# A change to a kernel

A Trainium2 kernel in raw Bass. Each change is traced through the code before it is run; then its result is given, and at the end why.

## The inputs

From the reference program:

~~~python
D_MODEL = 1024
BATCH = 1
SEQ = 256
DEPTH = 1
SB_HEADS = 8
SB_HEAD_DIM = 64
SB_WIDTH = SB_HEADS * SB_HEAD_DIM
SB_BLOCK = 128
POOL_WINDOWS = (2, 4, 8, 16)
POOL_GROUPS = 4
POOL_GROUP_DIM = 64
POOL_WIDTH = POOL_GROUPS * POOL_GROUP_DIM
GM_GROUPS = 4
GM_GROUP_DIM = 64
GM_WIDTH = GM_GROUPS * GM_GROUP_DIM
GM_CHUNK = 128
N_BRANCH = 3
D_FF = 4 * D_MODEL
RMS_EPS = 1e-6
IN_SIZES = (SB_WIDTH, SB_WIDTH, SB_WIDTH, POOL_WIDTH, GM_WIDTH, GM_WIDTH, N_BRANCH * D_MODEL)
D_IN = sum(IN_SIZES)
IN_SPLITS = tuple(int(s) for s in np.cumsum(IN_SIZES)[:-1])
DEPTH_2 = 2
N_MIXERS = 2
N_CONV_LAYERS = (DEPTH_2 + 1) // 2
N_ATTN_LAYERS = DEPTH_2 // 2
N_HEADS = 16
HEAD_DIM = D_MODEL // N_HEADS
MOBA_BLOCK = 256
MOBA_TOP_K = 3
Q_CHUNK = 64
CONV_WIDTH = 31
D_FF_2 = 4 * D_MODEL
N_MOD = 6
EPS = 1e-6
_drawn_inputs = setup_inputs
def setup_inputs(seed=0):
    out = dict(first_inputs(seed))
    for name, value in second_inputs(seed + 1).items():
        if name != "x":
            out[name + "_2"] = value
    return out
def setup_inputs(seed=0):
    import zlib
    import numpy as np
    out = dict(_drawn_inputs(seed))
    spreads = {}
    factors = {'gm_gain': 4.664,
     'b_spatial': 3.01,
     'mix_norm_g_2': 3.805,
     'conv_b_in_2': 8.0,
     'conv_dw_b_2': 8.0,
     'conv_ln_g_2': 4.692,
     'conv_ln_b_2': 8.0,
     'conv_b_out_2': 8.0,
     'attn_q_norm_g_2': 8.0,
     'attn_k_norm_g_2': 8.0}
    for name, (base, spread) in spreads.items():
        noise = np.random.default_rng([zlib.crc32(name.encode()), seed]).standard_normal(out[name].shape)
        drawn = base * np.exp(spread * noise) if base else spread * noise
        out[name] = __import__('jax').numpy.asarray(drawn.astype(out[name].dtype))
    for name, factor in factors.items():
        out[name] = (out[name] * factor).astype(out[name].dtype)
    return out
~~~

## The kernel

This version passes the check below. Parts that the changes do not touch are left out, as marked.

~~~python
from contextlib import ExitStack
import numpy as np
import concourse.bass as bass
from concourse import mybir
ALU = mybir.AluOpType
ACT = mybir.ActivationFunctionType
AX = mybir.AxisListType
F32 = mybir.dt.float32
F32R = mybir.dt.float32r
I32 = mybir.dt.int32
P = 128
SEQ = 256
TT = SEQ // P
D = 1024
# ... lines 15 to 17 left out
EPS = 1e-6
RSQRT_MAGIC = 1597463007.0
HD = 64
# ... lines 21 to 30 left out
U_OUT = 25
U_MLP = (29, 73, 121)
U_CIN, U_COUT = 61, 69
U_QKV, U_WO = 105, 117
N_UNITS = 153
C_ID, C_ONE, C_TRI, C_M01, C_KEEP, C_NEG, C_DIST, C_SEL, C_END = 0, 128, 256, 384, 512, 640, 768, 1152, 1184
PARAMS = {}
# ... lines 38 to 71 left out
def build_kernel(nc, x, w_in, w_pool, pool_scale, gm_gain, w_spatial, b_spatial, w_br_sb, w_br_pool,
# ... lines 73 to 78 left out
    with ctx:
# ... lines 80 to 96 left out
        X = place("X", [P, TT, D])
# ... lines 98 to 104 left out
        stat = place("stat", [P, 352])
# ... lines 106 to 117 left out
        row_a = row_area("row_a", 0, [P, D])
        row_b = row_area("row_b", 4096, [P, D])
        row_c = row_area("row_c", 8192, [P, D])
        junk_act = big("junk_act", 1024, [P, TT, 2, 512])
        junk_dve = big("junk_dve", 9216, [P, 512])
# ... lines 123 to 158 left out
        mid_acc = [hid_area("mid_acc0", 8192, [P, 512]), ada_acc]
# ... lines 160 to 166 left out
        ps = ctx.enter_context(nc.psum_tensor("ps", [P, 8, 512], F32))
# ... lines 168 to 175 left out
        def par(name, j=0, n=1):
            at = PARAMS[name][0] + j
            return pcol[:, at:at + n]
        def sem(name):
            return ctx.enter_context(nc.semaphore(name))
# ... lines 181 to 183 left out
        used = sem("used")
# ... lines 185 to 188 left out
        ada_kept = sem("ada_kept")
# ... lines 190 to 204 left out
        mod_ok = sem("mod_ok")
        x_ver = sem("x_ver")
# ... lines 207 to 213 stand in the diff
        whole_made = sem("whole_made")
        tr_done = sem("tr_done")
        hT_hi = sem("hT_hi")
        hT_lo = sem("hT_lo")
# ... lines 218 to 282 left out
        ss_post = sem("ss_post")
# ... lines 284 to 289 left out
        def split_lo(dve, n, slot, turn=False):
# ... lines 291 to 299 left out
        def dve_step(dve, u, j=None, turn=False):
            if not isinstance(u, int) or u + RING < N_UNITS:
                split_lo(dve, u + RING, slot_of(u, j), turn)
# ... lines 303 to 312 left out
        def unit_w(pe, u, j, act_h, act_l, k0, bank, first, nk=4):
# ... lines 314 to 325 left out
            last.then_inc(used, 1)
        def unit_w_by_k(pe, units, k0, banks, fill, nk=4):
# ... lines 328 to 330 left out
            def products(w, act, k, u, bank, start=False):
                wk = w[:, slot_of(u, None)].rearrange("p (k n) -> p k n", k=nk)[:, k]
                for ct in range(tiles):
                    o = ps[:, bank + ct // 2, (ct % 2) * SEQ:(ct % 2 + 1) * SEQ]
                    last = mm(pe, o, wk[:, ct * P:(ct + 1) * P], act[:, k0 + k], start and ct % 2 == 0)
                return last
            for k in range(nk):
                pe.wait_ge(hT_hi, 8 * fill + k0 + k + 1)
# ... lines 339 to 341 left out
                pe.wait_ge(hT_lo, 8 * fill + k0 + k + 1)
                for u, bank in zip(units, banks):
                    last = products(hi, hTl, k, u, bank)
                    if k == nk - 1:
                        last.then_inc(used, 1)
        def unit_x_by_k(pe, u, k0, outs, fill):
            pe.wait_ge(lo_made, u + 1)
            wh = hi[:, slot_of(u, None)].rearrange("p (k n) -> p k n", k=4)
            wl = lo[:, slot_of(u, None)].rearrange("p (k n) -> p k n", k=4)
            for k in range(4):
                pe.wait_ge(hT_hi, 8 * fill + k0 + k + 1)
                for tt in range(TT):
                    t = slice(tt * P, (tt + 1) * P)
                    mm(pe, outs(tt), hTh[:, k0 + k, t], wh[:, k], k0 == 0 and k == 0)
                    mm(pe, outs(tt), hTh[:, k0 + k, t], wl[:, k])
                pe.wait_ge(hT_lo, 8 * fill + k0 + k + 1)
                for tt in range(TT):
                    last = mm(pe, outs(tt), hTl[:, k0 + k, tt * P:(tt + 1) * P], wh[:, k])
# ... lines 360 to 382 stand in the diff
        def transposes(pe, src, ready):
            for k in range(KT):
                if k % 4 == 0:
                    pe.wait_ge(*ready[k // 4])
                for tt in range(TT):
# ... lines 388 to 396 stand in the diff
            for k in ks:
                o = tr_bank(k, NORM_BANKS[norm])[:, tt * P:(tt + 1) * P]
                last = nc.tensor.transpose(o, X[:, tt, k * P:(k + 1) * P], ident)
# ... lines 400 to 407 stand in the diff
        def merged_act(act, fill, b):
            for k in range(KT):
                act.wait_ge(tr_done, 4 * fill + k // 2 + 1)
                nc.scalar.activation(hTh[:, k], tr_bank(k), ACT.Identity, bias=0.0,
                                     scale=1.0).then_inc(hT_hi, 1)
        def merged_dve(dve, b):
            for k in range(KT):
                if k % 2 == 0:
                    dve.wait_ge(hT_hi, 8 * b + k + 2)
                nc.vector.tensor_tensor(hTl[:, k], tr_bank(k), hTh[:, k].bitcast(F32),
                                        ALU.subtract).then_inc(hT_lo, 1)
        def hT_act(act, norm, bias=None):
            for k in range(KT):
                act.wait_ge(whole_made, 8 * norm + k + 1)
                if bias is None:
                    ins = nc.scalar.activation(hTh[:, k], whole[:, k], ACT.Copy)
                else:
                    ins = nc.scalar.activation(hTh[:, k], whole[:, k], ACT.Identity, bias=bias(k))
                ins.then_inc(hT_hi, 1)
# ... lines 427 to 430 left out
        def hT_dve(dve, norm, b, scale, bias=None):
            bank = ps[:, ROW_BANK[norm], 0:SEQ]
            dve.wait_ge(rstd_row, norm + 1)
            nc.vector.tensor_tensor(whole[:, 0], whole[:, 0], bank, ALU.mult).then_inc(whole_made, 1)
# ... lines 435 to 452 left out
        def link(dve, ins):
            links["dve"] += 1
            ins.then_inc(dve_chain, 1)
            dve.wait_ge(dve_chain, links["dve"])
        def link_act(act, ins):
            links["act"] += 1
            ins.then_inc(act_chain, 1)
            act.wait_ge(act_chain, links["act"])
        def link_pool(pool, ins):
            links["pool"] += 1
            ins.then_inc(pool_chain, 1)
# ... lines 464 to 484 left out
        def halves(t, tt):
            return t[:, tt, 0:512], t[:, tt, 512:D]
        def ss_col(post, c, tt=0, n=1):
            at = 4 * post + 2 * c + tt
            return stat[:, at:at + n]
# ... lines 490 to 525 stand in the diff
                square_x(1, 0)
# ... lines 527 to 565 stand in the diff
            for _ in range(n):
                nc.tensor.matmul(ps[:, bank, 0:P], ones, ident, start=True, stop=True)
        def norm_pe(pe, norm, between=None):
            early, late = range(KT // 2), range(KT // 2, KT)
            if norm == 0:
                pe.wait_ge(x_in, 16)
                for tt in range(TT):
                    if tt:
# ... lines 574 to 595 stand in the diff
            return ps[:, base + 2 * tt + c]
        def y_half(tt, c):
            return halves((y_tmp, sqr)[tt][:].unsqueeze(1), 0)[c]
        def y_ready(eng, which, last, tt, c):
            if c == 0:
                eng.wait_ge(used, last)
            elif tt == 0:
                eng.wait_ge(tile0_done, which + 1)
            else:
                eng.wait_ge(used, last + 1)
        QUARTERS = ((0, 0), (1, 0), (0, 1), (1, 1))
        def post_act(act, which, last):
            nc.scalar.preload_act_table_set(LN_EXP)
            for tt, c in QUARTERS:
                if (tt, c) == (0, 1):
                    act_step(act, last - 1)
                y_ready(act, which, last, tt, c)
# ... lines 613 to 619 stand in the diff
                return nc.vector.tensor_tensor(y_half(tt, c), y_bank(tt, c), row[:, 512 * c:512 * c + 512],
                                               ALU.mult)
            def update(tt, c, done):
# ... lines 623 to 654 stand in the diff
                m = layer * 48 + (2, 5)[i] * 8 + k
                last = nc.tensor.matmul(ps[:, 6 + k // 4, (k % 4) * P:(k % 4 + 1) * P],
# ... lines 657 to 659 left out
        def keep_row(act, layer, i):
            act.wait_ge(row_bc, 2 * layer + i + 1)
            nc.scalar.activation((row_a, row_b)[i][:], pair(6).rearrange("p b n -> p (b n)"),
                                 ACT.Copy).then_inc(row_kept, 1)
        def hid(t, c):
# ... lines 665 to 676 stand in the diff
                unit_w(pe, u + 1, j + 1, hTh, hTl, 4, 4, False)
            def second(par_, u, j, chunk, after=(None, None), final=False):
# ... lines 679 to 697 stand in the diff
                   (lambda: ada_sum(pe, ADA_TAIL[m][0]), (lambda: gate_row(pe, m - 1, 1)) if m else None))
            def last_sum():
# ... lines 700 to 703 left out
        def mlp_act(act, m):
            u0 = U_MLP[m]
# ... lines 706 to 708 left out
            def hi_of(par_, chunk):
                act.wait_ge(sq_done, chunk + 1)
# ... lines 711 to 713 left out
            act.wait_ge(used, u0 + 2)
# ... lines 715 to 717 left out
            def body(u, s, js, chunk):
                for j in js:
                    if j % 4 == 1 and j < len(js) - 1:
                        act.wait_ge(used, u + (j + 1))
                        relu_of(chunk + j // 4)
                    act_step(act, u + j, j=s + j)
                    if j % 4 == 1 and j < len(js) - 1:
                        hi_of(1 - j // 4, chunk + j // 4)
# ... lines 726 to 740 left out
        ADA_MID = [(11, 0, 11), (12, 1, 6)]
        ADA_HEAD = ((2, 0, 8), (13, 1, 7), (22, 1, 10))
# ... lines 743 to 746 left out
        def ada_loop(m, i):
            return [(2 * i + (11 * m + 3 + q), m, 2 * i + q) for q in range(2)]
        def skip(m):
            return len(ADA_MID) if m else 0
        def mid_load(pool, q, h):
            at = 2 * q + h
            _, layer, c = ADA_MID[q]
            pool.wait_ge(ada_step, STEPS_BEFORE_MID + 4 * at - (0 if at else 4))
            src = rows3(ada_w_2[layer])[:, 4 * h:4 * h + 4, c * 512:c * 512 + 512]
            pool.dma_start(ada_raw[:, 0], src).then_inc(mid_landed, 16)
        def ada_load(sp, chunk, h):
            number, layer, c = chunk
# ... lines 759 to 761 left out
        def ada_sum(pe, number, acc=None, bank=6):
            acc = ada_acc if acc is None else acc
            pe.wait_ge(ada_step, number * 8 + 16)
            pe.wait_ge(ada_kept, number + 1)
            for q in range(4):
                last = nc.tensor.matmul(ps[:, bank, q:q + 1], acc[:, q * P:(q + 1) * P],
                                        ones[:, 0:1], start=True, stop=True)
            last.then_inc(ada_cols, 1)
        def ada_unit(dve, number, h, skipped=0):
            dve.wait_ge(ada_landed[h], (number - skipped) * 16 + 16)
            ada_half(dve, number, h, ada_raw[:, h], ada_acc)
        def mid_unit(dve, q, h):
            dve.wait_ge(mid_landed, 16 * (2 * q + h + 1))
            ada_half(dve, ADA_MID[q][0], h, ada_raw[:, 0], mid_acc[q])
        def ada_half(dve, number, h, rows, acc):
            for k in range(4):
                step = number * 8 + (8 + 4 * h + k)
                w, s = rows[:, k], cond[:, 4 * h + k:4 * h + k + 1]
                if h == 0 and k == 0:
                    ins = nc.vector.tensor_scalar(acc[:], w, s, None, ALU.mult)
                else:
                    dve.wait_ge(ada_step, step)
# ... lines 784 to 793 stand in the diff
            dve.wait_ge(ada_cols, number + 1)
            at = bass.ds(c * 4 + 48 * layer, 4)
            nc.vector.tensor_tensor(modT[:, at], ps[:, bank, 0:4], ada_bT[:, at], ALU.add).then_inc(ada_kept, 1)
        def mlp_dve(dve, m):
            u0 = U_MLP[m]
            def lo_of(par_, chunk):
                dve.wait_ge(hid_hi, chunk + 1)
                nc.vector.tensor_tensor(hid(hidl, par_).rearrange("p k n -> p (k n)"), sqr[:],
                                        hid(hidh, par_).rearrange("p k n -> p (k n)").bitcast(F32),
# ... lines 803 to 822 stand in the diff
                if j == 3:
                    ada_unit(dve, ADA_LAST[m][0], 1, skip(m))
                dve_step(dve, u0 + 26 + j)
# ... lines 826 to 833 left out
        def mlp_sp(sp, m, w1, w2, ada_free):
            u0 = U_MLP[m]
            v1, v2 = rows3(w1), rows3(w2)
            def first(n, j, c, h):
# ... lines 838 to 871 left out
        def mod_scale(layer, vec, k):
            return mod_shift(layer, vec + 1, k)
# ... lines 874 to 892 left out
        def row(v, n=D):
# ... lines 894 to 991 left out
        def _(pe):
# ... lines 993 to 1051 left out
            for s in range(12):
# ... lines 1053 to 1069 left out
                if s == 9:
# ... lines 1071 to 1077 left out
                    for g4 in range(4):
                        r = slice(HD * (g4 % 2), HD * (g4 % 2) + HD)
                        for tt in range(TT):
                            at = (g4 // 2) * SEQ + tt * P
# ... lines 1082 to 1094 left out
            def square(first, b, whole=False, between=lambda: None):
                for c in range(2):
                    if c:
                        between()
                    for h in range(2):
                        if c == 0:
                            pe.wait_ge(hT_lo, 8 * b + (8 if whole else 4 * h + 4))
                        unit_x(pe, first + 2 * c + h, None, hTh, hTl, 4 * h,
                               lambda tt, _, c=c: y_bank(tt, c), h == 0, final=c == 1 and h == 1)
            def square_by_rows(first, b):
# ... lines 1105 to 1112 stand in the diff
                    last = nc.tensor.transpose(ps[:, 6, g * P:(g + 1) * P], dwrow[:, g], ident)
                last.then_inc(dw_tr, 1)
            square(U_OUT, 1, between=conv_taps)
# ... lines 1116 to 1154 left out
            for k in range(2):
                last = mm(pe, ps[:, 4, 0:SEQ], ones, cacc[:, k], k == 0)
# ... lines 1157 to 1165 stand in the diff
            moments(2)
            moments(3).then_inc(cs_sum, 1)
            stay_warm(18)
# ... lines 1169 to 1183 left out
            def qk_transposes(src, first):
                pe.wait_ge(qk_n, 1 + first // 4)
                for f in range(4):
                    if first + f >= 2:
                        pe.wait_ge(qk_T, first + f - 1)
                    for k in (2 * f, 2 * f + 1):
                        for tt in range(TT):
                            at = (k % 2) * SEQ + tt * P
# ... lines 1192 to 1201 left out
            qkv(4)
            qk_transposes(Qs, 0)
# ... lines 1204 to 1211 stand in the diff
                        pe.wait_ge(qk_T, 8)
                    if s >= 2:
                        pe.wait_ge(s_arg, 2 * (s - 1))
                    for i in range(2):
                        b, r = 4 + 2 * (s % 2) + i, slice(HD * i, HD * i + HD)
                        mm(pe, ps[:, b, 0:P], qT2[r, s, 0:P], kT2[r, s, 0:P], True)
                        mm(pe, ps[:, b, P:384], qT2[r, s, P:SEQ], kT2[r, s, :]).then_inc(s_z, 1)
# ... lines 1219 to 1234 left out
                if s >= 4:
                    k = s - 4
                    pe.wait_ge(s_pT, k + 1)
                    if k >= 2:
                        pe.wait_ge(hT_lo, 56 + k - 1)
# ... lines 1240 to 1432 left out
        def _(dve):
# ... lines 1434 to 1531 left out
            for c in range(2):
                dve.wait_ge(used, U_BR + c + 1)
# ... lines 1534 to 1537 left out
            dve.wait_ge(used, U_BR + 3)
# ... lines 1539 to 1542 left out
            dve.wait_ge(used, U_BR + 4)
            for c in range(2):
                g = gate[:, 4 + c]
                link(dve, nc.vector.tensor_tensor(g, g, pair(2 * c), ALU.mult))
                dve.wait_ge(two_merged, c + 1)
                nc.vector.tensor_tensor(gate[:, c], gate[:, c], g, ALU.add).then_inc(merged, 1)
# ... lines 1549 to 1556 stand in the diff
            no_tap = CH * (TAPS % 4)
# ... lines 1558 to 1566 stand in the diff
                sc = (layer * 6 + vec + 1) * 8
                g = par("mix_g" if vec == 0 else "mlp_g", 8 * layer, 8)
# ... lines 1569 to 1577 stand in the diff
            mod_hT(2, 3, 0, 0, U_MLP[0] + 31)
            dve.wait_ge(tr_done, 16)
            link(dve, nc.vector.memset(u_pad[:, :, :, 0:PAD], 0.0))
            link(dve, nc.vector.memset(u_pad[:, :, :, PAD + SEQ:], 0.0))
            def glu(c):
                if c >= 2:
                    dve.wait_ge(*taps_in(c - 2))
                for i in range(2):
                    dve.wait_ge(glu_sig, 2 * c + i + 1)
                    nc.vector.scalar_tensor_tensor(
                        out=u_pad[:, c % 2, i, PAD:PAD + SEQ],
                        in0=ps[:, chunk_bank(c), i * SEQ:(i + 1) * SEQ],
                        scalar=par("conv_b_in", 2 * c + i), in1=csg[:, c % 2, i], op0=ALU.add,
                        op1=ALU.mult).then_inc(u_ok, 1)
            for c in range(CHUNKS):
# ... lines 1593 to 1599 stand in the diff
            for k in range(KT):
                if k < 2:
                    nc.vector.tensor_tensor(cacc[:, k], cacc[:, k], cmean[:], ALU.subtract).then_inc(cs_xc, 1)
                else:
                    dve.wait_ge(conv_pe, 2 * (k // 2) + 2)
                    nc.vector.scalar_tensor_tensor(
                        out=cacc[:, k], in0=ps[:, 4 + k // 2, (k % 2) * SEQ:(k % 2 + 1) * SEQ],
# ... lines 1607 to 1612 stand in the diff
                                    ALU.add).then_inc(var_ok, 1)
            dve.wait_ge(var_ok, 1)
# ... lines 1615 to 1626 left out
            for k in range(KT + 2):
                if k < KT:
# ... lines 1629 to 1632 left out
                    nc.vector.scalar_tensor_tensor(out=cxc[:, k], in0=cacc[:, k],
                                                   scalar=par("conv_ln_g", k), in1=crstd[:],
# ... lines 1635 to 1647 stand in the diff
            gated_dve(dve, 3, U_MLP[1] + 31, row_b, lambda k: mod_scale(1, 0, k))
            mod_hT(4, 6, 1, 0, U_MLP[1] + 31)
            for c in range(6):
                for h in range(2):
                    dve_step(dve, U_QKV + 2 * c + h)
                if c < 4:
                    dve.wait_ge(qk_sq, c + 1)
                    nc.vector.tensor_reduce(stat[:, 64 + 16 * c:80 + 16 * c].rearrange("p (t h) -> p t h", t=TT),
                                            qsq[:].rearrange("p t (h d) -> p t h d", d=HD), AX.X,
                                            ALU.add).then_inc(qk_ss, 1)
                if c in (1, 3):
                    dve.wait_ge(qk_ss, c + 1)
                    dve.wait_ge(qk_kept, c + 1)
                    at = 32 * (c // 2)
# ... lines 1662 to 1671 left out
            for s in range(PAIRS + 5):
                if s < PAIRS:
                    if s >= 4:
                        dve.wait_ge(s_tr, s - 3)
                    for i in range(2):
                        dve.wait_ge(s_z, 2 * s + i + 1)
                        slope = float(np.float32(2.0 ** (-8.0 * (2 * s + i + 1) / AT_HEADS))) / SCALE
                        nc.vector.scalar_tensor_tensor(out=aS[:, s % 4, i], in0=dist, scalar=slope,
                                                       in1=ps[:, 4 + 2 * (s % 2) + i, 0:384],
                                                       op0=ALU.mult, op1=ALU.add).then_inc(s_arg, 1)
                    dve.wait_ge(s_arg, 2 * s + 2)
                    for j, c in enumerate(query_tiles):
                        ins = nc.vector.tensor_reduce(s_col(s, 2 * j, 2), aS[:, s % 4, :, c], AX.X, ALU.max)
# ... lines 1685 to 1693 left out
                if s >= 5:
                    k = s - 5
                    dve.wait_ge(hT_hi, 56 + k + 1)
                    nc.vector.tensor_tensor(hTl[:, k], ps[:, k % 2, 0:SEQ], hTh[:, k].bitcast(F32),
                                            ALU.subtract).then_inc(hT_lo, 1)
            for u in range(U_WO, U_WO + 2):
                dve_step(dve, u, turn=u == U_WO)
# ... lines 1701 to 1707 stand in the diff
        @block.gpsimd
        def _(pool):
# ... lines 1710 to 1715 left out
            pool.wait_ge(ada_kept, 2 + 1)
            src = pp
            for g, w in enumerate(WINDOWS):
                dst, at = (pa, pb)[g % 2], w - 1
# ... lines 1720 to 1727 left out
            for c in range(2):
                pool.wait_ge(product_ok, c + 1)
                nc.gpsimd.tensor_tensor(gate[:, c], gate[:, c], gate[:, 2 + c], ALU.add).then_inc(two_merged, 1)
            pool.wait_ge(o_lo, 8)
            pool.dma_start(row_a[:], row(g_mix_post[0])).then_inc(row_a_in, 16)
            pool.dma_start(row_b[:], row(g_ff_post[0])).then_inc(row_b_in, 16)
            pool.dma_start(row_c[:], row(conv_b_out_2[0])).then_inc(row_c_in, 16)
# ... lines 1735 to 1790 left out
~~~

## The check

Each version is built for the chip and then run in the instruction-level simulator with its race detector on. The run must end, and the outputs must be finite and agree with the reference within bounds. A version can fail by a data race, a semaphore race, a deadlock, NaN or inf, wrong values, a read of memory that it has not written, or a refusal by the build. The simulator fills memory that was never written with NaN and refuses most reads of bytes that still belong to an earlier tile. The race detector takes semaphore waits and drains, with what follows from them, as order. Queue order serves between TensorE's matmuls and transposes, except in the row-tile case below; on another engine it does not order a compute instruction's write after an earlier compute instruction's read, whatever the distance. It also counts as data races, when nothing orders them, two engines on one PSUM bank and 32-partition quadrant, reads included; two matmuls from different row tiles of one tiling mode into one bank and quadrant; and two Pool instructions in which different Q7 cores both read or both write the same 16 partitions, the cores being counted from each operand's start partition. A wait on an engine's compute instruction covers its earlier compute instructions. Most reads of SBUF or PSUM bytes last written under another tensor's name are refused, padding included.

## Change 1, to the kernel above

~~~diff
--- before.py
+++ after.py
@@ -207,7 +207,10 @@
         x_half = sem("x_half")
         tile0_done = sem("tile0_done")
         ss_act = sem("ss_act")
-        mean_ok = sem("mean_ok")
+        x_part = sem("x_part")
+        tile1_half = sem("tile1_half")
+        last_square = sem("last_square")
+        first_sums = sem("first_sums")
         guess_ok = sem("guess_ok")
         rstd_ok = sem("rstd_ok")
         rstd_row = sem("rstd_row")
@@ -360,23 +363,30 @@
             last.then_inc(used, 1)
         def mm(pe, o, lhs, rhs, start=False):
             return nc.tensor.matmul(o, lhs, rhs, start=start, stop=False, skip_group_check=True)
-        def unit_x(pe, u, j, act_h, act_l, k0, outs, first, nk=4, cols=512, final=False, need=None):
+        def unit_x(pe, u, j, act_h, act_l, k0, outs, first, nk=4, cols=512, final=False, need=None, tail=None):
             slot = slot_of(u, j)
             pe.wait_ge(lo_made, u + 1)
             wh = hi[:, slot].rearrange("p (k n) -> p k n", k=nk)
             wl = lo[:, slot].rearrange("p (k n) -> p k n", k=nk)
+            def products(o, tt, n, start, need=None):
+                t = slice(tt * P, (tt + 1) * P)
+                for k in range(nk):
+                    if need is not None:
+                        pe.wait_ge(hT_lo, need + k0 + k + 1)
+                    mm(pe, o, act_h[:, k0 + k, t], wh[:, k, n], start and k == 0)
+                    mm(pe, o, act_l[:, k0 + k, t], wh[:, k, n])
+                    last = mm(pe, o, act_h[:, k0 + k, t], wl[:, k, n])
+                return last
+            if tail is not None:
+                products(outs(0, 0), 0, slice(0, cols), first).then_inc(tile0_done, 1)
+                products(outs(1, 0)[:, 0:SEQ], 1, slice(0, SEQ), first).then_inc(tile1_half, 1)
+                products(ps[:, tail, 0:SEQ], 1, slice(SEQ, cols), True).then_inc(used, 1)
+                return
             parts = UNIT // nk // cols
             for tt in range(TT):
-                t = slice(tt * P, (tt + 1) * P)
                 for c in range(parts):
-                    o = outs(tt, c)
-                    n = slice(c * cols, (c + 1) * cols)
-                    for k in range(nk):
-                        if need is not None and tt == 0 and c == 0:
-                            pe.wait_ge(hT_lo, need + k0 + k + 1)
-                        mm(pe, o, act_h[:, k0 + k, t], wh[:, k, n], first and k == 0)
-                        mm(pe, o, act_l[:, k0 + k, t], wh[:, k, n])
-                        last = mm(pe, o, act_h[:, k0 + k, t], wl[:, k, n])
+                    last = products(outs(tt, c), tt, slice(c * cols, (c + 1) * cols), first,
+                                    need if tt == 0 and c == 0 else None)
                 if final and tt == 0:
                     last.then_inc(tile0_done, 1)
             last.then_inc(used, 1)
@@ -388,9 +398,10 @@
                     last = nc.tensor.transpose(tr_bank(k)[:, tt * P:(tt + 1) * P], src(tt, k), ident)
                 if k % 2:
                     last.then_inc(tr_done, 1)
-        NORM_BANKS = ((4, 5, 6, 7), (6, 7, 0, 1), (4, 5, 6, 7), (6, 7, 0, 1), (4, 5, 6, 7), (0, 1, 2, 3))
+        NORM_BANKS = ((4, 5, 6, 7), (6, 7, 0, 1), (4, 5, 6, 7), (6, 7, 0, 1), (4, 6, 7, 2), (0, 1, 2, 6))
         ROW_BANK = (3, 3, 3, 3, 3, 7)
-        WARM_BANK = (2, 2, 2, 2, 2, 6)
+        WARM_BANK = (2, 4, 2, 2, 5, 3)
+        TAIL_BANK = (None, None, 5, 5, 3, 5)
         def tr_bank(k, banks=(4, 5, 6, 7)):
             return ps[:, banks[k // 2], (k % 2) * SEQ:(k % 2 + 1) * SEQ]
         def x_transposes(pe, norm, ks, tt):
@@ -400,8 +411,8 @@
                 if k % 2 and tt == TT - 1:
                     last.then_inc(tr_done, 1)
         def row_of_rstd(pe, norm):
-            pe.wait_ge(rstd_ok, norm + 1)
             for tt in range(TT):
+                pe.wait_ge(rstd_ok, 2 * norm + tt + 1)
                 last = nc.tensor.matmul(ps[:, ROW_BANK[norm], tt * P:(tt + 1) * P],
                                         rstd_col(0, tt).broadcast_to([P, P]), ident, start=True, stop=True)
             last.then_inc(rstd_row, 1)
@@ -490,36 +501,55 @@
         def rstd_col(post, tt=0, n=1):
             at = 8 + 2 * post + tt
             return stat[:, at:at + n]
-        def mean_col(post, tt, n):
-            at = 16 + 2 * post + tt
+        def first_col(post, tt, n=1):
+            at = 32 + 2 * post + tt
             return stat[:, at:at + n]
-        def guess_act(act, root, post, tt, n):
-            act.wait_ge(mean_ok, root + 1)
-            y = rstd_col(post, tt, n)
-            link_act(act, nc.scalar.activation(y, mean_col(post, tt, n), ACT.Ln))
+        PART_SS = stat[:, 36:37]
+        NORM_ROOT, POST_ROOT = (0, 4, 8, 10, 12, 14), (2, 6)
+        SS_BEFORE = (0, 3, 6, 9, 13, 17)
+        def root_act(act, root, post, tt):
+            y = rstd_col(post, tt)
+            act.wait_ge(first_sums, root + tt + 1)
+            link_act(act, nc.scalar.activation(y, ss_col(post, 1, tt), ACT.Ln, bias=first_col(post, tt)))
             nc.scalar.activation(y, y, ACT.Exp, scale=-0.5).then_inc(guess_ok, 1)
-        def mean_dve(dve, post, tt, n):
-            nc.vector.scalar_tensor_tensor(out=mean_col(post, tt, n), in0=ss_col(post, 0, tt, n), scalar=EPS,
-                                           in1=ss_col(post, 1, tt, n), op0=ALU.add,
-                                           op1=ALU.add).then_inc(mean_ok, 1)
-        def newton_dve(dve, root, post, tt, n):
-            y, v, at = rstd_col(post, tt, n), mean_col(post, tt, n), 24 + 2 * post + tt
-            a = stat[:, at:at + n]
-            dve.wait_ge(mean_ok, root + 1)
-            dve.wait_ge(guess_ok, root + 1)
-            link(dve, nc.vector.tensor_tensor(a, y, y, ALU.mult))
-            link(dve, nc.vector.scalar_tensor_tensor(out=a, in0=a, scalar=-0.5, in1=v, op0=ALU.mult,
+        def first_sum_dve(dve, post, tt):
+            nc.vector.tensor_scalar(first_col(post, tt), ss_col(post, 0, tt), EPS, None,
+                                    ALU.add).then_inc(first_sums, 1)
+        def half_col(post, tt):
+            at = 24 + 2 * post + tt
+            return stat[:, at:at + 1]
+        def half_mean_dve(dve, root, post, tt):
+            dve.wait_ge(first_sums, root + tt + 1)
+            link(dve, nc.vector.tensor_scalar(half_col(post, tt), ss_col(post, 1, tt), first_col(post, tt), -0.5,
+                                              ALU.add, ALU.mult))
+        def newton_dve(dve, root, post, tt):
+            y, at = rstd_col(post, tt), 16 + 2 * post + tt
+            a = stat[:, at:at + 1]
+            dve.wait_ge(guess_ok, root + tt + 1)
+            link(dve, nc.vector.scalar_tensor_tensor(out=a, in0=y, scalar=half_col(post, tt), in1=y, op0=ALU.mult,
                                                      op1=ALU.mult))
-            link(dve, nc.vector.scalar_tensor_tensor(out=y, in0=a, scalar=1.5, in1=y, op0=ALU.add,
-                                                     op1=ALU.mult))
-        NORM_ROOT, POST_ROOT = (0, 3, 6, 7, 8, 9), (1, 4)
+            ins = nc.vector.scalar_tensor_tensor(out=y, in0=a, scalar=1.5, in1=y, op0=ALU.add, op1=ALU.mult)
+            if post:
+                link(dve, ins)
+            else:
+                ins.then_inc(rstd_ok, 1)
         def norm_act(act, norm, free, bias=None):
             def square_x(tt, c):
                 nc.scalar.activation(junk_act[:, tt, c], halves(X, tt)[c], ACT.Square,
                                      scale=D ** -0.5, accum_out=ss_col(0, c, tt)).then_inc(ss_act, 1)
+            root = NORM_ROOT[norm]
             if norm == 0:
                 act.wait_ge(x_in, 16)
-            elif norm > 2:
+            if norm <= 2:
+                for tt in range(TT):
+                    for c in range(2 - tt):
+                        if norm:
+                            act.wait_ge((x_half, x_ver)[c], 2 * (norm - 1) + tt + 1)
+                        square_x(tt, c)
+                    if tt == 0:
+                        act.wait_ge(ss_act, SS_BEFORE[norm] + 2)
+                        root_act(act, root, 0, 0)
+            else:
                 nc.scalar.preload_act_table_set(LN_EXP)
                 act.wait_ge(x_half, 2 * norm)
                 square_x(0, 0)
@@ -527,39 +557,49 @@
                 act_step(act, free - 2)
                 act.wait_ge(x_ver, 2 * norm - 1)
                 square_x(0, 1)
-            if norm <= 2:
-                if norm:
-                    act.wait_ge(x_half, 2 * norm - 1)
-                square_x(0, 0)
-                if norm:
-                    act.wait_ge(x_ver, 2 * norm - 1)
-                square_x(0, 1)
-                if norm:
-                    act.wait_ge(x_half, 2 * norm)
-                square_x(1, 0)
-            guess_act(act, NORM_ROOT[norm], 0, 0, TT)
+                act.wait_ge(ss_act, SS_BEFORE[norm] + 3)
+                root_act(act, root, 0, 0)
+                act.wait_ge(x_part, norm - 2)
+                nc.scalar.activation(junk_act[:, 1, 1, 0:SEQ], X[:, 1, 512:768], ACT.Square,
+                                     scale=D ** -0.5, accum_out=PART_SS).then_inc(ss_act, 1)
+            act.wait_ge(last_square, norm + 1)
+            root_act(act, root, 0, 1)
             if free:
                 act_step(act, free - 1)
             else:
                 split_hi(act, 0, 0)
             hT_act(act, norm, bias)
-        def square_last(dve):
-            x = halves(X, 1)[1]
-            link(dve, nc.vector.scalar_tensor_tensor(out=junk_dve[:], in0=x, scalar=1.0 / D, in1=x,
-                                                     op0=ALU.mult, op1=ALU.mult,
-                                                     accum_out=ss_col(0, 1, 1)))
-        def norm_dve(dve, norm, scale=None):
+        def square_last(dve, n):
+            x = X[:, 1, D - n:D]
+            nc.vector.scalar_tensor_tensor(out=junk_dve[:, 0:n], in0=x, scalar=1.0 / D, in1=x, op0=ALU.mult,
+                                           op1=ALU.mult, accum_out=ss_col(0, 1, 1)).then_inc(last_square, 1)
+        def norm_dve(dve, norm, scale=None, between=lambda: None):
+            root = NORM_ROOT[norm]
             if norm == 0:
                 dve.wait_ge(x_in, 16)
+            if norm <= 2:
+                if norm:
+                    dve.wait_ge(x_ver, 2 * norm)
+                for tt in range(TT):
+                    dve.wait_ge(ss_act, SS_BEFORE[norm] + (1, 3)[tt])
+                    first_sum_dve(dve, 0, tt)
+                    if tt == 0:
+                        square_last(dve, 512)
             else:
+                dve.wait_ge(ss_act, SS_BEFORE[norm] + 4)
+                dve.wait_ge(first_sums, root + 1)
+                nc.vector.scalar_tensor_tensor(out=first_col(0, 1), in0=ss_col(0, 0, 1), scalar=EPS,
+                                               in1=PART_SS, op0=ALU.add, op1=ALU.add).then_inc(first_sums, 1)
                 dve.wait_ge(x_ver, 2 * norm)
-            square_last(dve)
-            dve.wait_ge(ss_act, 3 * norm + 3)
-            mean_dve(dve, 0, 0, TT)
+                square_last(dve, SEQ)
+            half_mean_dve(dve, root, 0, 0)
+            dve.wait_ge(last_square, norm + 1)
+            half_mean_dve(dve, root, 0, 1)
             if norm:
                 first_scaled(dve, norm, scale)
-            newton_dve(dve, NORM_ROOT[norm], 0, 0, TT)
-            dve_inc(rstd_ok)
+            newton_dve(dve, root, 0, 0)
+            between()
+            newton_dve(dve, root, 0, 1)
         def dve_inc(s, n=1):
             nc.vector.sem_inc(s, n)
         def stay_warm(n, bank=7):
@@ -574,22 +614,27 @@
                         between()
                     x_transposes(pe, norm, range(KT), tt)
             elif norm <= 2:
-                stay_warm(6, bank=5)
+                if norm == 1:
+                    ada_sum(pe, ADA_HEAD[0][0], bank=5)
+                stay_warm((2, 6)[norm - 1], bank=4)
                 for tt in range(TT):
                     if tt:
-                        stay_warm(4, bank=5 if norm == 1 else 2)
+                        stay_warm(5, bank=4 if norm == 1 else 2)
                     pe.wait_ge(x_half, 2 * (norm - 1) + tt + 1)
                     x_transposes(pe, norm, early, tt)
                     pe.wait_ge(x_ver, 2 * (norm - 1) + tt + 1)
                     x_transposes(pe, norm, late, tt)
-                stay_warm(4, bank=5 if norm == 1 else 2)
+                stay_warm(6, bank=4 if norm == 1 else 2)
             else:
                 if norm == 4:
                     pe.wait_ge(row_kept, 2)
                 for ks, done in ((early, x_half), (late, x_ver)):
                     for tt in range(TT):
+                        if norm == 3 and done is x_ver and tt:
+                            ada_sum(pe, ADA_HEAD[1][0], bank=4)
                         pe.wait_ge(done, 2 * (norm - 1) + tt + 1)
                         x_transposes(pe, norm, ks, tt)
+                stay_warm(2 if norm == 3 else 4, bank=WARM_BANK[norm])
             row_of_rstd(pe, norm)
             stay_warm(5 if norm else 2, bank=WARM_BANK[norm])
         def y_bank(tt, c, base=0):
@@ -613,7 +658,8 @@
                 nc.scalar.activation(junk_act[:, tt, c], y_bank(tt, c), ACT.Square,
                                      scale=D ** -0.5, accum_out=ss_col(1, c, tt)).then_inc(ss_post, 1)
                 if c:
-                    guess_act(act, POST_ROOT[which] + tt, 1, tt, 1)
+                    act.wait_ge(ss_post, 4 * which + 3 + tt)
+                    root_act(act, POST_ROOT[which], 1, tt)
         def post_dve(dve, which, last, row):
             def times_row(tt, c):
                 y_ready(dve, which, last, tt, c)
@@ -623,32 +669,42 @@
                 x = halves(X, tt)[c]
                 nc.vector.scalar_tensor_tensor(out=x, in0=y_half(tt, c), scalar=rstd_col(1, tt), in1=x,
                                                op0=ALU.mult, op1=ALU.add).then_inc(done, 1)
+            root = POST_ROOT[which]
             for q, (tt, c) in enumerate(QUARTERS[:3]):
                 dve.wait_ge(ss_post, 4 * which + q + 1)
                 link(dve, times_row(tt, c))
-            mean_dve(dve, 1, 0, 1)
-            newton_dve(dve, POST_ROOT[which], 1, 0, 1)
+                if c == 0:
+                    first_sum_dve(dve, 1, tt)
+            half_mean_dve(dve, root, 1, 0)
+            newton_dve(dve, root, 1, 0)
             update(0, 0, x_half)
             dve.wait_ge(ss_post, 4 * which + 4)
-            mean_dve(dve, 1, 1, 1)
+            half_mean_dve(dve, root, 1, 1)
             update(0, 1, x_ver)
             link(dve, times_row(1, 1))
-            newton_dve(dve, POST_ROOT[which] + 1, 1, 1, 1)
+            newton_dve(dve, root, 1, 1)
             update(1, 0, x_half)
             update(1, 1, x_ver)
-        def gated_dve(dve, which, last, row, scale=None, base=0):
-            for tt, c in QUARTERS:
+        def gated_dve(dve, which, last, row, scale=None, base=0, between=lambda: None):
+            for tt, c in QUARTERS[:3]:
                 y_ready(dve, which, last, tt, c)
                 y, x = y_half(tt, c), halves(X, tt)[c]
                 link(dve, nc.vector.tensor_tensor(y, y_bank(tt, c, base), row[:, 512 * c:512 * c + 512], ALU.mult))
-                ins = nc.vector.tensor_tensor(x, x, y, ALU.add)
-                if c == 0:
-                    ins.then_inc(x_half, 1)
-                    dve.wait_ge(x_half, 2 * which + tt + 1)
-                    continue
-                ins.then_inc(x_ver, 1)
+                nc.vector.tensor_tensor(x, x, y, ALU.add).then_inc((x_half, x_ver)[c], 1)
             if scale is not None:
-                norm_dve(dve, which + 1, scale)
+                dve.wait_ge(ss_act, SS_BEFORE[which + 1] + 1)
+                first_sum_dve(dve, 0, 0)
+            dve.wait_ge(tile1_half, which - 1)
+            y, x = y_half(1, 1), halves(X, 1)[1]
+            link(dve, nc.vector.tensor_tensor(y, y_bank(1, 1, base), row[:, 512:D], ALU.mult))
+            nc.vector.tensor_tensor(x, x, y, ALU.add).then_inc(x_part, 1)
+            dve.wait_ge(used, last + 1)
+            y, x = y[:, 0:SEQ], X[:, 1, 768:D]
+            dve.wait_ge(x_part, which - 1)
+            link(dve, nc.vector.tensor_tensor(y, ps[:, TAIL_BANK[which], 0:SEQ], row[:, 768:D], ALU.mult))
+            nc.vector.tensor_tensor(x, x, y, ALU.add).then_inc(x_ver, 1)
+            if scale is not None:
+                norm_dve(dve, which + 1, scale, between)
         def gate_row(pe, layer, i):
             pe.wait_ge(ada_kept, (11, 21, 22, 24)[2 * layer + i] + 1)
             for k in range(KT):
@@ -665,12 +721,13 @@
             return t[:, 4 * (c % 2):4 * (c % 2) + 4]
         def mlp_pe(pe, m):
             u0 = U_MLP[m]
+            if m < 2:
+                pe.wait_ge(ada_kept, ADA_HEAD[m][0] + 2)
             for h in range(2):
                 unit_w_by_k(pe, [u0 + h], 4 * h, [4], (2, 5, 8)[m])
             for b in range(4):
                 nc.tensor.matmul(ps[:, b, 0:2], zero_r[:], zero_r[:, 0:2], start=True, stop=False,
                                  skip_group_check=True)
-            ada_sum(pe, ADA_HEAD[m][0])
             def first(c, u, j, chunk):
                 pe.wait_ge(relu_done, chunk)
                 unit_w(pe, u, j, hTh, hTl, 0, 4, True)
@@ -679,19 +736,24 @@
                 pe.wait_ge(hid_lo, chunk)
                 for h in range(2):
                     unit_x(pe, u + h, j + h, hid(hidh, par_), hid(hidl, par_), 0,
-                           lambda tt, c, h=h: y_bank(tt, h), False, final=final and h == 1)
+                           lambda tt, c, h=h: y_bank(tt, h), False, final=final and h == 1,
+                           tail=TAIL_BANK[2 * m + 1] if final and h == 1 else None)
                     if after[h] is not None:
                         after[h]()
-            with nc.tensor.Fori(0, 3, 1) as i:
+            def two_chunks(i, numbers):
                 n, s = 8 * i + (u0 + 2), u0 + 2
                 first(1, n, s, 2 * i + (8 * m + 1))
                 second(0, n + 2, s + 2, 2 * i + (8 * m + 1))
-                if m < 2:
-                    ada_sum(pe, ada_loop(m, i)[0][0])
+                if numbers:
+                    ada_sum(pe, numbers[0])
                 first(2, n + 4, s + 4, 2 * i + (8 * m + 2))
                 second(1, n + 6, s + 6, 2 * i + (8 * m + 2))
-                if m < 2:
-                    ada_sum(pe, ada_loop(m, i)[1][0])
+                if len(numbers) > 1:
+                    ada_sum(pe, numbers[1])
+            with nc.tensor.Fori(0, 3 if m < 2 else 2, 1) as i:
+                two_chunks(i, [chunk[0] for chunk in ada_loop(m, i)] if m < 2 else [])
+            if m == 2:
+                two_chunks(2, [ADA_HEAD[m][0]])
             n = u0 + 26
             first(7, n, n, 8 * m + 7)
             second(0, n + 2, n + 2, 8 * m + 7,
@@ -784,10 +846,8 @@
                     ins = nc.vector.scalar_tensor_tensor(out=acc[:], in0=w, scalar=s, in1=acc[:],
                                                          op0=ALU.mult, op1=ALU.add)
                 ins.then_inc(ada_step, 1)
-        def late_steps(dve, last, chunk, skipped=0):
+        def late_steps(dve, last):
             for h in range(2):
-                if chunk is not None:
-                    ada_unit(dve, chunk[0], h, skipped)
                 dve_step(dve, last - 1 + h)
         def ada_keep(dve, chunk, bank=6):
             number, layer, c = chunk
@@ -803,20 +863,21 @@
                                         ALU.subtract).then_inc(hid_lo, 1)
             dve_step(dve, u0)
             dve_step(dve, u0 + 1)
-            ada_keep(dve, ADA_HEAD[m])
             lo_of(0, 8 * m)
             def body(u, s, js, chunk, ada):
                 for j in js:
-                    if ada is not None and j % 2 == 0:
+                    if j // 4 < len(ada) and j % 2 == 0:
                         ada_unit(dve, ada[j // 4][0], j // 2 % 2, skip(m))
                     dve_step(dve, u + j, j=s + j)
                     if j % 4 == 1:
                         lo_of(1 - j // 4, chunk + j // 4)
-                    if ada is not None and j in (3, 7):
-                        ada_keep(dve, ada[j // 7])
-            with nc.vector.Fori(0, 3, 1) as i:
+                    if j // 4 < len(ada) and j % 4 == 3:
+                        ada_keep(dve, ada[j // 4])
+            with nc.vector.Fori(0, 3 if m < 2 else 2, 1) as i:
                 body(8 * i + (u0 + 2), u0 + 2, range(8), 2 * i + (8 * m + 1),
-                     ada_loop(m, i) if m < 2 else None)
+                     ada_loop(m, i) if m < 2 else [])
+            if m == 2:
+                body(16 + (u0 + 2), u0 + 2, range(8), 4 + (8 * m + 1), [ADA_HEAD[m]])
             for j in range(4 if m < 2 else 3):
                 if j < 2:
                     ada_unit(dve, ADA_TAIL[m][0], j, skip(m))
@@ -1105,8 +1166,8 @@
                 for h in range(2):
                     for c in range(2):
                         unit_x(pe, first + 2 * h + c, None, hTh, hTl, 4 * h,
-                               lambda tt, _, c=c: y_bank(tt, c), h == 0, final=c == 1 and h == 1,
-                               need=8 * b if c == 0 else None)
+                               lambda tt, _, c=c: y_bank(tt, c), h == 0, need=8 * b if c == 0 else None,
+                               tail=TAIL_BANK[2] if c == 1 and h == 1 else None)
             def conv_taps():
                 pe.wait_ge(dw_in, 16 * TAP_GROUPS)
                 for g in range(2):
@@ -1157,9 +1218,9 @@
             last.then_inc(first_sum, 1)
             conv(1)
             pe.wait_ge(first_mean, 1)
-            ada_sum(pe, ADA_MID[1][0], mid_acc[1], 7)
             moments(0)
             conv(2)
+            ada_sum(pe, ADA_MID[1][0], mid_acc[1], 7)
             moments(1)
             pe.wait_ge(ada_kept, MID_FIRST + 2 + 1)
             conv(3)
@@ -1204,8 +1265,8 @@
             qkv(5, lambda: qk_transposes(Ks, 4))
             def out_unit(h, c):
                 unit_x(pe, U_WO + 2 * h + c, None, hTh, hTl, 4 * h,
-                       lambda tt, _: y_bank(tt, c, 4), h == 0, final=c == 1 and h == 1,
-                       need=56 if c == 0 else None)
+                       lambda tt, _: y_bank(tt, c, 4), h == 0, need=56 if c == 0 else None,
+                       tail=TAIL_BANK[4] if c == 1 and h == 1 else None)
             for s in range(PAIRS + 4):
                 if s < PAIRS:
                     if s == 0:
@@ -1549,8 +1610,9 @@
             merged_dve(dve, 1)
             for u in range(U_BR + 2, U_OUT):
                 dve_step(dve, u)
-            for u in range(U_OUT, U_OUT + 2):
-                dve_step(dve, u)
+            for h in range(2):
+                ada_unit(dve, ADA_HEAD[0][0], h)
+                dve_step(dve, U_OUT + h)
             dve.wait_ge(dw_tr, 1)
             at, n = PARAMS["conv_dw"]
             link(dve, nc.vector.tensor_copy(pcol[:, at:at + n], ps[:, 6, 0:n]))
@@ -1558,9 +1620,9 @@
             nc.vector.memset(pcol[no_tap:P, at + n - N_CH:at + n], 0.0).then_inc(dw_ok, 1)
             dve.wait_ge(row_a_in, 16)
             post_dve(dve, 0, U_OUT + 3, row_a)
-            norm_dve(dve, 1, lambda k: par("g_ff_pre", k))
+            norm_dve(dve, 1, lambda k: par("g_ff_pre", k), lambda: ada_keep(dve, ADA_HEAD[0], 5))
             hT_dve(dve, 1, 2, lambda k: par("g_ff_pre", k))
-            late_steps(dve, U_OUT + 3, ADA_HEAD[0])
+            late_steps(dve, U_OUT + 3)
             mlp_dve(dve, 0)
             dve.wait_ge(row_b_in, 16)
             def mod_scales(layer, vec):
@@ -1569,9 +1631,9 @@
                 link(dve, nc.vector.scalar_tensor_tensor(out=modT[:, sc:sc + 8], in0=modT[:, sc:sc + 8],
                                                          scalar=1.0, in1=g, op0=ALU.add, op1=ALU.mult))
                 dve_inc(mod_ok)
-            def mod_hT(norm, b, layer, vec, last, chunk=None):
+            def mod_hT(norm, b, layer, vec, last):
                 hT_dve(dve, norm, b, lambda k: mod_scale(layer, vec, k), lambda k: mod_shift(layer, vec, k))
-                late_steps(dve, last, chunk, skip(norm - 2))
+                late_steps(dve, last)
             mod_scales(0, 0)
             post_dve(dve, 1, U_MLP[0] + 31, row_b)
             norm_dve(dve, 2, lambda k: mod_scale(0, 0, k))
@@ -1593,7 +1655,8 @@
                 dve_step(dve, U_CIN + 2 * c)
                 glu(c)
                 dve_step(dve, U_CIN + 2 * c + 1)
-                mid_unit(dve, c // 2, c % 2)
+                if c < 3:
+                    mid_unit(dve, c // 2, c % 2)
                 if c == 2:
                     ada_keep(dve, ADA_MID[0], 7)
             dve.wait_ge(first_mean, 1)
@@ -1607,6 +1670,8 @@
                         scalar=par("conv_dw_b", k), in1=cmean[:], op0=ALU.add,
                         op1=ALU.subtract).then_inc(cs_xc, 1)
                 if k == 1:
+                    mid_unit(dve, 1, 1)
+                if k == 3:
                     ada_keep(dve, ADA_MID[1], 7)
             dve.wait_ge(cs_sum, 1)
             nc.vector.tensor_scalar(cvar[:], ps[:, 4, SEQ:2 * SEQ], 1.0 / D, EPS, ALU.mult,
@@ -1635,13 +1700,15 @@
                                                    op0=ALU.mult, op1=ALU.mult).then_inc(cs_ln, 1)
                 if k >= 2:
                     conv_lo(dve, k - 2)
-            for u in range(U_COUT, U_COUT + 2):
-                dve_step(dve, u, turn=u == U_COUT)
+            for h in range(2):
+                dve_step(dve, U_COUT + h, turn=h == 0)
+                ada_unit(dve, ADA_HEAD[1][0], h, skip(1))
             dve.wait_ge(pool_x, 1)
             dve.wait_ge(row_kept, 1)
             mod_scales(0, 3)
-            gated_dve(dve, 2, U_COUT + 3, row_a, lambda k: mod_scale(0, 3, k))
-            mod_hT(3, 5, 0, 3, U_COUT + 3, ADA_HEAD[1])
+            gated_dve(dve, 2, U_COUT + 3, row_a, lambda k: mod_scale(0, 3, k),
+                      between=lambda: ada_keep(dve, ADA_HEAD[1], 4))
+            mod_hT(3, 5, 0, 3, U_COUT + 3)
             mlp_dve(dve, 1)
             mod_scales(1, 0)
             dve.wait_ge(row_kept, 2)
@@ -1701,7 +1768,7 @@
             mod_scales(1, 3)
             dve.wait_ge(row_kept, 3)
             gated_dve(dve, 4, U_WO + 3, row_a, lambda k: mod_scale(1, 3, k), base=4)
-            mod_hT(5, 8, 1, 3, U_WO + 3, ADA_HEAD[2])
+            mod_hT(5, 8, 1, 3, U_WO + 3)
             mlp_dve(dve, 2)
             dve.wait_ge(row_kept, 4)
             gated_dve(dve, 5, U_MLP[2] + 31, row_b)
~~~

### Trace

1. The hunks in order.
 - Semaphores: `mean_ok` goes; `x_part`, `tile1_half`, `last_square`, `first_sums` come.
 - `unit_x`: inner `products`, and a `tail` path ending in its own bank.
 - `NORM_BANKS[4]`, `NORM_BANKS[5]`, `WARM_BANK` change; `TAIL_BANK` is new. `row_of_rstd` waits per tile.
 - Norm statistics: `first_col` (stat 32-35), `PART_SS` (36), `half_col` (24-27), Newton scratch 16-19; new `root_act`, `half_mean_dve`, `newton_dve`, `norm_act`, `norm_dve`.
 - `norm_pe`: `ada_sum` calls with banks 5 and 4, new warm-up banks. `post_act`, `post_dve`, `gated_dve` rewritten.
 - `mlp_pe`, `mlp_dve`: head `ada_sum`/`ada_keep` moved; for m = 2 the Fori runs 2 trips plus an unrolled one.
 - Conv: `ada_sum` of `ADA_MID[1]` after `conv(2)`; `mid_unit(1, 1)` at k = 1, keep at k = 3.
 - Head `ada_unit` calls move ahead to the `U_OUT` and `U_COUT` steps.

2. Does the tail split give right sums? `products(outs(1, 0)[:, 0:SEQ], ...)` adds the last unit only to columns 0:256 of the (1,1) bank; columns 256:512 keep the earlier units' sum. The last unit's part for 256:512 goes to `ps[:, tail, 0:SEQ]` with start True. `gated_dve` adds `row * y_bank(1, 1)` over all 512 columns, then `row[:, 768:D] * tail` into `X[:, 1, 768:D]`. The two parts make the full sum. In `square_by_rows` the tail unit has h = 1, so h = 0 has already started the bank.

3. Tail counts. `tile1_half` rises once for which = 2, 3, 4, 5, to 1, 2, 3, 4; the wait is `which - 1`. `x_part` follows the same count and `norm_act` waits `norm - 2`: norm 3 waits for 1. `tile0_done` still rises once per output: which 0 and 1 keep `final` with tail None, the others take the tail path. `used` rises once, after the last product, so the slot is not freed early.

4. Can the tail bank meet another reader? Which 2: bank 5 held conv results read by DVE at k = 2, 3, well before the output units, whose inputs descend from them. Which 3 and 5: bank 5 is the hidden unit's second bank, and `second` waits `hid_lo`, which follows the relu's read. Which 4: y banks are 4-7 and the tail is 3; the output units wait for hT_lo, which comes after the softmax stages. While PE writes the tail bank, DVE reads (1,1) in bank 3 or 7. These are different banks, so the collision rule that the Trainium skill gives in its PSUM page is kept.

5. Are new transposition banks free? Norm 4, (4, 6, 7, 2): PE waits `row_kept` 2 before 6 and 7; bank 2 is y(1,0), whose read precedes the `x_ver` increment that late transposes await. Norm 5, (0, 1, 2, 6): bank 6 is y(1,0) at base 4, again read before `x_ver` 9. Warm banks 5 (norm 4) and 3 (norm 5) are written after `x_ver` 8 and 10, hence after the tail reads. Row banks 3 and 7 come after `rstd_ok`. `hT` reads of these banks are partly in left-out lines.

6. Root counters. Each norm or post uses two values: norm 0 takes 1-2, post 0 3-4, norm 1 5-6, post 1 7-8, norms 2 to 5 9-16. `NORM_ROOT` (0, 4, 8, 10, 12, 14) and `POST_ROOT` (2, 6) agree for both `first_sums` and `guess_ok`. `ss_act`: three per norm through 2, then squares (0,0), (1,0), (0,1) and the part, four each; `SS_BEFORE` 0, 3, 6, 9, 13, 17 matches.

7. Could ACT and DVE block each other at norm 0? ACT does (0,0), (0,1), then awaits `first_sums` 1; DVE makes that after `ss_act` 1, then squares its own half, and only then awaits `ss_act` 3. ACT goes on to (1,0). No cycle. Norm 3: in `gated_dve` DVE awaits `ss_act` 10 after three quarters; ACT needs only `x_half` 6. ACT's part square needs `x_part` 1, issued before DVE awaits 13. That also advances.

8. Are the statistic columns ordered? `half_mean_dve` reads `ss_col(0, 1, 0)` behind `ss_act` 3 or 4 of its norm, and `ss_col(0, 1, 1)` behind `last_square`. ACT's Ln reads `first_col` behind `first_sums`; DVE rewrites it next norm after `guess_ok`. Ln to Exp is linked. ACT's next rewrite of `rstd_col(0, tt)` follows a `first_sums` increment issued after DVE waited on `rstd_row`, so PE's read is covered. Newton's last op in a norm is unlinked, but PE waits `rstd_ok` 2*norm+tt+1, and scratch columns differ by tile.

9. Newton's arithmetic: half = -0.5*(ss1 + first), a = y*half*y, y = (a + 1.5)*y. That is the usual step. For norms above 2, first = ss(1,0) + EPS + part and the last square covers 256 columns, so all 1024 are counted once.

10. `gated_dve` drops the `x_half` wait. Does a reuse lose its order? (0,0), (1,0), (0,1) and (1,1) use distinct halves of `y_tmp` and `sqr`, and distinct X halves. The reuse of `y[:, 0:SEQ]` and the second update of X columns 768:D stand behind `dve.wait_ge(x_part, which - 1)`. Closed.

11. Head sums. Number 2: PE awaits `ada_step` 32 and `ada_kept` 3; DVE makes the steps before `post_dve`, and keeps from bank 5 between the Newton steps. `mlp_pe` waits `ada_kept` 4 before writing banks 4 and 5. Number 13: bank 4, kept before `ada_kept` 15, also awaited. Warm matmuls in norm 1 use bank 4 and in norm 3 bank 2, so neither meets the keep. The vector work precedes the PE wait, so no cycle there.

12. Conv. PE awaits `ada_step` after `conv(2)`; DVE produces it at k = 1, before needing `conv_pe` 4 from `conv(1)`. The keep at k = 3 awaits `ada_cols` 13, after `moments(0)` and `conv(2)`, whose printed inputs are ready. `conv(3)`, in bank 7, stands behind the `ada_kept` wait; `MID_FIRST` is in a left-out line.

13. m = 2. Trips 0 and 1 plus the third cover units u0+2 to u0+25, as before. In the third, DVE does number 22 at j = 0 and 2 and keeps at j = 3; PE sums it after `second(0)`. Integer u reaches 146 in `dve_step`, the same units as before. Number 22 is layer 1's chunk 10, a gate column needed only by the tail `gate_row` at `ada_kept` 25.

14. Could earlier or later use of `ada_raw` stall SP's loads? The loads of the head chunks are in left-out lines and unaltered. Moving `ada_unit` two steps earlier, and number 22 later, depends on where they stand in SP's queue. The printed lines show no cycle.

15. `junk_act[:, 1, 1, 0:SEQ]` is newly written, but lies within the declared tensor, below `junk_dve`. It is never read.

16. Every printed count and bank closes. The riskiest new access is DVE's read of bank (1,1) while PE fills the tail bank; `tile1_half` and the separate bank close it. The remaining doubt is a stall from SP's unseen load order. The forecast is a pass.

Verdict before the run: it passes the check (chance of passing: 77 in 100).

### Result

The version passed the check. It also gave the right result on a Trainium2 chip.

## Why change 1 passed

A near version deadlocked:

~~~text
DeadlockException: Deadlock detected!
simulate(): machine quiescent with 28 timeline(s) still parked — deadlock:
  core 0 I-130: parked on SemWait { wait: SyncWait { sync_type: semaphore, id: 105, ant_name: Some("lo_made"), wait_mode: sem_ge_imm, wait_value: Some(1), wait_reg: None }, receive_overhead_ns: 0 }
  core 0 I-5993: parked on SemWait { wait: SyncWait { sync_type: semaphore, id: 137, ant_name: Some("first_sums"), wait_mode: sem_ge_imm, wait_value: Some(1), wait_reg: None }, receive_overhead_ns: 8 }
[cut]
~~~

From that version to this one:

~~~diff
--- before.py
+++ after.py
@@ -581,8 +581,9 @@
                 if norm:
                     dve.wait_ge(x_ver, 2 * norm)
-                square_last(dve, 512)
-                dve.wait_ge(ss_act, SS_BEFORE[norm] + 3)
                 for tt in range(TT):
+                    dve.wait_ge(ss_act, SS_BEFORE[norm] + (1, 3)[tt])
                     first_sum_dve(dve, 0, tt)
+                    if tt == 0:
+                        square_last(dve, 512)
             else:
                 dve.wait_ge(ss_act, SS_BEFORE[norm] + 4)
~~~

The change makes ACT and DVE trade norm sums one tile at a time, so the two can block each other.

At norm 0 ACT squares (0,0) and (0,1), which brings `ss_act` to 2. Then `root_act(act, root, 0, 0)` runs `act.wait_ge(first_sums, root + tt + 1)`, a wait for 1. The square of (1,0), which makes `ss_act` 3, is issued only after that.

DVE must therefore give the first sum while `ss_act` stands at 1 or 2. `dve.wait_ge(ss_act, SS_BEFORE[norm] + (1, 3)[tt])` does so: it waits for 1 at tile 0, calls `first_sum_dve(dve, 0, 0)`, does `square_last`, and waits for 3 only for tile 1.

The near version waited for `SS_BEFORE[norm] + 3`, that is 3, before either sum. ACT held back the third square until `first_sums` reached 1, which DVE could not raise. The message shows I-5993 parked on `first_sums` at 1, likely ACT's first `root_act`. I-130, parked on `lo_made` at 1, is likely a follower.

The rule, a wait that only instructions behind the partner's own wait can meet, comes from the code; the message shows the `first_sums` side of it, DVE's wait on `ss_act` is not in the printed part, and the repair that passed bears it out.

The trace in hindsight. The forecast was right. Step 7 decided it: it took the norm 0 exchange in order, with DVE's first sum after `ss_act` 1 and its wait for 3 only later, and found no cycle. That is the place where the near version stopped.

No step that the forecast rests on is false. Step 15's "newly written" holds only for the norms: `post_act` already wrote `junk_act[:, tt, c]` at (1, 1) before the change.

Recounted and correct: the `SS_BEFORE` totals 0, 3, 6, 9, 13, 17, `tile1_half` 1 to 4, and units to 146.

Steps 5, 12 and 14 rested partly on left-out lines: the `hT` reads, `MID_FIRST` and SP's load order. The passing run settles the stall doubted in steps 14 and 16, for the simulator; the chip run gave the right result. Step 16 named DVE's read of bank (1,1) while PE fills the tail bank as the riskiest access; the near version broke at the sums of step 7.

To carry over. When a joint two-tile statistic is split so that one engine waits for the first tile's sum before issuing the second tile's work, check that the other engine's wait before that sum counts only increments issued ahead of the first engine's wait.
